# A change to a kernel

A Trainium2 kernel in raw Bass. Each change is traced through the code before it is run; then its result is given, and at the end why.

## The inputs

From the reference program:

~~~python
D_MODEL = 1024
BATCH = 1
SEQ = 256
DEPTH = 2
N_MIXERS = 2
N_A_LAYERS = (DEPTH + 1) // 2
N_B_LAYERS = DEPTH // 2
CHUNK = 128
GATE_WIDTH = D_MODEL
GATE_GROUPS = 8
GATE_GROUP_DIM = GATE_WIDTH // GATE_GROUPS
WINDOW_DILATIONS = ((128, 1), (512, 4), (2048, 16))
N_DIL_GROUPS = len(WINDOW_DILATIONS)
ATT_HEADS = 8
HEAD_DIM = 64
ATT_WIDTH = ATT_HEADS * HEAD_DIM
N_BUCKETS = 32
MAX_EXACT = N_BUCKETS // 2
REL_MAX_DISTANCE = max(w for w, _ in WINDOW_DILATIONS)
D_FF = 4 * D_MODEL
EPS = 1e-6
NEG_INF = -1e30
CHUNK_2 = 64
POOL_WINDOWS = (2, 4, 8, 16)
N_POOL_GROUPS = len(POOL_WINDOWS)
POOL_GROUP_DIM = D_MODEL // N_POOL_GROUPS
CONV_WIDTH = 3
D_FF_2 = ((8 * D_MODEL // 3 + 255) // 256) * 256
N_SUB = 3
N_MOD = 3
RMS_EPS = 1e-6
N_POOL_LAYERS = (DEPTH + 1) // 2
N_CONV_LAYERS = DEPTH // 2
_drawn_inputs = setup_inputs
def setup_inputs(seed=0):
    out = dict(first_inputs(seed))
    for name, value in second_inputs(seed + 1).items():
        if name != "x":
            out[name + "_2"] = value
    return out
def setup_inputs(seed=0):
    import zlib
    import numpy as np
    out = dict(_drawn_inputs(seed))
    spreads = {}
    factors = {'a_ln_b': 4.474}
    for name, (base, spread) in spreads.items():
        noise = np.random.default_rng([zlib.crc32(name.encode()), seed]).standard_normal(out[name].shape)
        drawn = base * np.exp(spread * noise) if base else spread * noise
        out[name] = __import__('jax').numpy.asarray(drawn.astype(out[name].dtype))
    for name, factor in factors.items():
        out[name] = (out[name] * factor).astype(out[name].dtype)
    return out
~~~

## The kernel

This version passes the check below. Parts that the changes do not touch are left out, as marked.

~~~python
from contextlib import ExitStack
import math
import numpy as np
import concourse.bass as bass
from concourse import mybir
ALU = mybir.AluOpType
ACT = mybir.ActivationFunctionType
AX_X = mybir.AxisListType.X
F32 = mybir.dt.float32
F32R = mybir.dt.float32r
P = 128
D = 1024
KT = D // P
TOKENS = 256
TT = TOKENS // P
SLAB = 2048
UPK = 4
UPN = SLAB // UPK
DOWNK = SLAB // D
RING = 5
LEAD = 3
FILL = 4
# ... lines 23 to 27 left out
COLS = D // 2
MLP_CHUNKS = D_FF // UPN
FFN_CHUNKS = D_FF_2 // HALF
HEADS = 8
HD = 64
WINDOWS = ((128, 1), (512, 4), (2048, 16))
NG = len(WINDOWS)
# ... lines 35 to 40 left out
GROUPS = 8
ADA_COLS = 9 * D
ADA_UNITS = ADA_COLS // UPN
POOL_WINDOWS = (2, 4, 8, 16)
# ... lines 45 to 51 stand in the diff
ADA_AT = {"mlp0": 0, "qkv": MLP_CHUNKS, "mlp1": MLP_CHUNKS + 4, "ffn0": ADA_UNITS + 2, "ffn1": ADA_UNITS + FFN_CHUNKS - 1}
def ada_steps(first, last):
    return 8 * (1 + max(ADA_ORDER.index(u) for u in range(first, last + 1)))
MODS = {"mlp1": (0,), "ffn0": (1, 2), "ffn1": (3,), "ffn2": (4, 5)}
# ... lines 56 to 88 left out
        self.slab, self.up, self.tr, self.split, self.norm = slab, up, tr, split, norm
# ... lines 90 to 94 left out
    m, q = divmod(c - 2, MOD_FILLS)
    return (MODS[name][m], q) if 0 <= m < len(MODS.get(name, ())) else (None, None)
def plan():
    def fused(name, slabs, chunks):
# ... lines 99 to 107 stand in the diff
        ("attn", 0, 0, 6 * PAIRS, 0, 0),
        ("attn_out", 2, 0, 0, 0, 0),
        fused("mlp1", 4, MLP_CHUNKS),
        ("final1", 0, 0, 0, 0, 1),
# ... lines 112 to 120 left out
    at, c = {}, [0, 0, 0, 0, 0]
    for name, *n in parts:
        at[name] = Phase(*c)
# ... lines 124 to 126 left out
def build(nc, x, mix_norm_g, mlp_norm_g, final_norm_g, a_w_in, a_ln_g, a_ln_b, a_w_s, a_b_s, a_w_out,
# ... lines 128 to 130 left out
    at = plan()
    N_SLABS = at["end"].slab
    ctx = ExitStack()
    with ctx:
        def sb(name, shape, dt=F32):
            return ctx.enter_context(nc.sbuf_tensor(name, shape, dt))
        def sem(name):
            return ctx.enter_context(nc.semaphore(name))
        raw_at = -(-nc.sbuf_base // 32) * 32
        raw = sb("raw", [P, RING, SLAB])
        w_lo = nc.alloc_sbuf_tensor_at("w_lo", [P, RING, SLAB], F32R, offset=raw_at)
        w_hi = sb("w_hi", [P, RING, SLAB], F32R)
        ada_raw = sb("ada_raw", [P, 2, SLAB])
        ada_acc = sb("ada_acc", [P, ADA_COLS])
        res = sb("res", [P, TT, D])
        xn = sb("xn", [P, TT, D])
# ... lines 147 to 150 left out
        mid = sb("mid", [P, TT, UPN])
        pre = sb("pre", [P, TT, UPN])
        hT_hi = sb("hT_hi", [P, 4, TOKENS], F32R)
        hT_lo = sb("hT_lo", [P, 4, TOKENS], F32R)
        flip = sb("flip", [P, 2, P])
# ... lines 156 to 161 stand in the diff
        msq = sb("msq", [P, TT])
        rstd = sb("rstd", [P, TT])
        neg_half = sb("neg_half", [P, 1])
        mod_sum = sb("mod_sum", [P, 2 * KT])
        mod = sb("mod", [P, 3, 2 * KT])
        gain = sb("gain", [P, 3, KT])
        den = sb("den", [P, 2 * HEADS])
        rden = sb("rden", [P, 2 * HEADS])
        nmx = sb("nmx", [P, 2 * HEADS])
        stats = sb("stats", [P, TT, 2, 6])
        mv = sb("mv", [P, TT, 2])
        region = sb("region", [P, 9232])
        g_u = region[:, 0:2048].rearrange("p (t n) -> p t n", t=TT)
        g_v = region[:, 2048:4096].rearrange("p (t n) -> p t n", t=TT)
        ln_g = region[:, 4096:5120]
        ln_b = region[:, 5120:6144]
# ... lines 178 to 183 stand in the diff
        mask_sb = ada_acc[0:N_BUCKETS + 1, tail:ADA_COLS].rearrange("p (g n) -> p g n", g=NG)
        bias_v = ada_acc[0:HEADS, tail:ADA_COLS]
        bias_t = ada_acc[:, 5 * D:8 * D].rearrange("p (b e g n) -> p b e g n", b=2, e=2, g=NG)
        qkT = region[:, 0:6144].rearrange("p (f n) -> p f n", f=24)
# ... lines 188 to 194 left out
        uT = region[:, 5120:5120 + KT * (TOKENS + 2)].rearrange("p (k n) -> p k n", k=KT)
        conv = region[:, 7184:7184 + KT * TOKENS].rearrange("p (k n) -> p k n", k=KT)
        up_ps = ctx.enter_context(nc.psum_tensor("up_ps", [P, TT, UPN], F32))
        acc = ctx.enter_context(nc.psum_tensor("acc", [P, TT, D], F32))
# ... lines 199 to 211 stand in the diff
        up0_ready, acc_ready = sem("up0_ready"), sem("acc_ready")
        tr_ready, tr_hi, tr_read = sem("tr_ready"), sem("tr_hi"), sem("tr_read")
        y_half, xT_ready = sem("y_half"), sem("xT_ready")
        res_ready, sumsq_ready, rstd_ready = ([sem(f"{n}{t}") for t in range(TT)]
                                              for n in ("res_ready", "sumsq_ready", "rstd_ready"))
        xn_ready = sem("xn_ready")
        msq_ready = sem("msq_ready")
        gelu_done, relu_done, mlp_mid = sem("gelu_done"), sem("relu_done"), sem("mlp_mid")
        var_ready, ln_rstd, vn_ready, mix_ready, gated = (sem("var_ready"), sem("ln_rstd"), sem("vn_ready"),
                                                          sem("mix_ready"), sem("gated"))
        cond_ready = sem("cond_ready")
        bias_ps_ready, bias_sb_ready = sem("bias_ps_ready"), sem("bias_sb_ready")
        qkv_copied = sem("qkv_copied")
        score_ready, logit_ready, prob_ready = sem("score_ready"), sem("logit_ready"), sem("prob_ready")
        norm_ready, bank_shared = sem("norm_ready"), sem("bank_shared")
        pv_ready, o_hi, o_lo = sem("pv_ready"), sem("o_hi"), sem("o_lo")
        silu_done, ffn_mid = sem("silu_done"), sem("ffn_mid")
        mod_ready = sem("mod_ready")
        gate_ps_ready, gate_ready = sem("gate_ps_ready"), sem("gate_ready")
        pool_landed, sums_ready, pool_hi, pool_lo = sem("pool_landed"), sem("sums_ready"), sem("pool_hi"), sem("pool_lo")
        means_ready, means_scaled, pool_moved = sem("means_ready"), sem("means_scaled"), sem("pool_moved")
        conv_copied, u_ready, conv_hi, conv_lo = sem("conv_copied"), sem("u_ready"), sem("conv_hi"), sem("conv_lo")
        conv_step = sem("conv_step")
        dve_step = sem("dve_step")
# ... lines 236 to 243 stand in the diff
        ffn_view = lambda r: r.rearrange("p (k h n) -> p k h n", k=UPK, h=2)
        def up_src(w, s, col):
            return w[s * 512:(s + 1) * 512, bass.ds(col, UPN)].rearrange("(k p) n -> p k n", p=P)
# ... lines 247 to 257 left out
        def probs_of(t, e):
            c0 = (0, 2 * NG * P)[t] + e * NG * P * (t + 1)
# ... lines 260 to 264 left out
        def turned_of(p, e, k):
            flat = ada_raw[:, p % 2, :]
            if k == 0:
                return flat[:, e * NG * TOKENS:(e + 1) * NG * TOKENS].rearrange("p (g n) -> p g n", g=NG)
            if e == 0:
                return flat[:, 2 * NG * TOKENS:2 * NG * TOKENS + NG * P].rearrange("p (g n) -> p g n", g=NG)
# ... lines 271 to 287 stand in the diff
                    sp.wait_ge(slab_used, g - RING + 1)
                dst = view(raw[:, slot, :])
                for h in range(2):
                    if len(src.shape) == 4:
                        part = (slice(None), slice(None), h)
# ... lines 293 to 299 stand in the diff
                v = w[s * 512:(s + 1) * 512, :].rearrange("(k p) (h n) -> p k h n", p=P, h=2)
                return v[:, :, :, bass.ds(col, HALF)]
            g = at["gate_in"].slab
            for n, chunk in enumerate((2, 3, 0, 1)):
# ... lines 304 to 310 stand in the diff
                    sp.dma_start(mask_sb, masks).then_inc(mask_landed, 16)
            for k in range(4):
                load(g, down_src(a_w_out[0], k * DOWNK * P), down_view)
                g += 1
            def mlp(name, layer):
# ... lines 316 to 327 left out
            sp.wait_ge(bias_sb_ready, 1)
            sp.dma_start(bias_rows.rearrange("(h n) -> h n", h=HEADS), bias_v).then_inc(bias_stored, 16)
# ... lines 330 to 334 left out
            sp.wait_ge(bias_stored, 16)
# ... lines 336 to 338 left out
            for h in range(HEADS):
                if h >= 4 and h % 2 == 0:
                    sp.wait_ge(logit_ready, 2 * h - 4)
                load_bias(sp, h)
            mlp("mlp1", 1)
            sp.wait_ge(xn_ready, 4 * XN["mlp1"] + 4)
            sp.dma_start(gF, final_norm_g.rearrange("(a n) -> a n", a=1).to_broadcast([P, D])).then_inc(gF_landed, 16)
            def gate_rows(layer):
                if layer:
                    sp.wait_ge(res_ready[1], 2 * NORM["ffn2"])
                for s in range(3):
                    sp.dma_start(gate_B[:, s, :], ada_b_2[layer:layer + 1, (3 * s + 2) * D:(3 * s + 3) * D]
                                 .to_broadcast([P, D])).then_inc(row_landed, 16)
# ... lines 352 to 366 left out
            sp.dma_start(pool_w, means).then_inc(pool_landed, 16)
            sp.dma_start(ps_B, pool_scale_2.to_broadcast([P, D])).then_inc(ps_landed, 16)
# ... lines 369 to 382 left out
            sp.dma_start(gF, final_g_2.rearrange("(a n) -> a n", a=1).to_broadcast([P, D])).then_inc(gF_landed, 16)
            for t in range(TT):
                for c in range(2):
                    sp.wait_ge(xn_ready, 4 * XN["final2"] + 2 * t + c + 1)
                    sp.dma_start(out[0, t * P:(t + 1) * P, c * COLS:(c + 1) * COLS], xn[:, t, c * COLS:(c + 1) * COLS])\
                        .then_inc(out_stored, 16)
            sp.wait_ge(out_stored, 32 * TT)
        @block.gpsimd
        def _(pool):
            nc.gpsimd.memset(flip[:, :, :], 0.0).then_inc(consts_ready, 1)
            nc.gpsimd.memset(ones[:, :], 1.0).then_inc(consts_ready, 1)
            nc.gpsimd.memset(neg_half[:, :], -0.5).then_inc(consts_ready, 1)
            pool.wait_ge(consts_ready, 3)
            nc.gpsimd.memset(rel[N_BUCKETS:N_BUCKETS + 1, :], 1.0).then_inc(consts_ready, 1)
            pool.wait_ge(consts_ready, 4)
            nc.gpsimd.affine_select(out=ident, in_=ident, compare_op=ALU.not_equal, fill=1.0, base=0,
# ... lines 399 to 407 stand in the diff
            def root_of(src, by, op, t, ready):
                nc.gpsimd.tensor_scalar(msq[:, t:t + 1], src, by, EPS, op, ALU.add).then_inc(msq_ready, 1)
                scaled[0] += 1
                pool.wait_ge(msq_ready, scaled[0])
                inverse_root(msq[:, t:t + 1], rstd[:, t:t + 1], ready)
            def norm(n, t):
                pool.wait_ge(sumsq_ready[t], 2 * n + 2)
# ... lines 415 to 420 stand in the diff
            for names in (("mlp0",), ("qkv",), ("mlp1",), ("final1", "ffn0"), ("pool",), ("ffn1",), ("ffn2",),
                          ("conv_in",), ("ffn3",), ("final2",)):
                for t in range(TT):
                    for name in names:
                        norm(NORM[name], t)
        @block.scalar
        def _(act):
# ... lines 428 to 435 stand in the diff
                act.wait_ge(tr_ready, tr + 1)
                src = tr_ps[:, tr % 2, 0:dst.shape[1] * P].rearrange("p (f n) -> p f n", n=P)
                nc.scalar.activation(dst, src, ACT.Copy).then_inc(tr_hi, 1)
            def squares(n, t):
# ... lines 440 to 452 stand in the diff
                        k = b * FILL + q
                        scale, bias = gain_of(k)
                        dst, src = xn[:, t, k * P:(k + 1) * P], tr_ps[:, fill % 2, q * P:(q + 1) * P]
                        if bias is None:
                            a = nc.scalar.activation(dst, src, ACT.Copy, scale=scale)
                        else:
                            a = nc.scalar.activation(dst, src, ACT.Identity, bias=bias, scale=scale)
                        if q == FILL // 2 - 1:
                            a.then_inc(y_half, 1)
                    a.then_inc(tr_read, 1)
            def enter(name, gain_of, before=(), after=(), sub=None):
                norms = [NORM[name]] if name != "ffn0" else [NORM["final1"], NORM["ffn0"]]
                for g in before:
                    ahead(g)
                for n in norms:
                    squares(n, 0)
                if sub is not None:
                    act.wait_ge(mod_ready, sub + 1)
                if gain_of is not None:
                    norm_out(name, 0, gain_of)
                for n in norms:
                    squares(n, 1)
                if gain_of is not None:
# ... lines 476 to 481 stand in the diff
            def load_ada(u, s):
                layer, unit = divmod(ADA_ORDER[u], ADA_UNITS)
                if u:
# ... lines 485 to 510 stand in the diff
            for n in range(NORM_FILLS):
                t, b = divmod(n, KT // FILL)
# ... lines 513 to 518 stand in the diff
                unit0 = ADA_AT[name]
                def hidden(c, t, g):
                    if t == 0:
                        act.wait_ge(up0_ready, p.up + c + 1)
                    else:
                        act.wait_ge(slab_used, g + 2)
                    nc.scalar.activation(pre[:, t, :], up_ps[:, t, :], ACT.Relu).then_inc(relu_done, 1)
                    act.wait_ge(relu_done, 2 * (m0 + c) + t + 1)
                    nc.scalar.activation(mid[:, t, :], pre[:, t, :], ACT.Square).then_inc(mlp_mid, 1)
# ... lines 528 to 549 left out
                ahead(g + 1)
                transposed(0)
                for c in range(1, MLP_CHUNKS):
                    step(c, g + 4 * c - 2)
# ... lines 554 to 560 stand in the diff
                g = p.slab + 2 * c
                if c == 0:
                    load_ada(ADA_AT["qkv"], 0)
                load_ada(ADA_AT["qkv"] + (c + 1) // 2, (c + 1) % 2)
                ahead(g)
                for t in range(TT):
# ... lines 567 to 570 left out
                    nc.scalar.activation(stage[c % 3][:, t, 0:UPN], up_ps[:, t, :], ACT.Copy).then_inc(qkv_copied, 1)
# ... lines 572 to 698 left out
            for c in range(6):
# ... lines 700 to 709 left out
                if c == 4:
                    for k in range(KT):
                        act.wait_ge(tr_ready, at["conv_out"].tr + k + 1)
                        nc.scalar.activation(uT[:, k, CONV_W - 1:], tr_ps[:, (at["conv_out"].tr + k) % 2, 0:TOKENS],
                                             ACT.Copy).then_inc(tr_read, 1)
# ... lines 715 to 717 left out
            for k in range(0, KT, 2):
                act.wait_ge(tr_read, at["conv_out"].tr + KT + k + 2)
                nc.scalar.activation(xT_hi[:, k:k + 2, :], conv[:, k:k + 2, :], ACT.Copy).then_inc(conv_hi, 1)
# ... lines 721 to 726 left out
        def _(dve):
            steps = [0]
            def own(ins):
                ins.then_inc(dve_step, 1)
                steps[0] += 1
                dve.wait_ge(dve_step, steps[0])
            def split_lo(n):
                if n < N_SLABS:
                    slot = n % RING
# ... lines 736 to 741 stand in the diff
                dve.wait_ge(tr_hi, h + 1)
                src = tr_ps[:, tr % 2, 0:lo.shape[1] * P].rearrange("p (f n) -> p f n", n=P)
                nc.vector.tensor_tensor(lo, src, hi.bitcast(F32), ALU.subtract).then_inc(tr_read, 1)
            def scale_tokens(n, t):
                dve.wait_ge(rstd_ready[t], n + 1)
                for c in range(2):
                    cols = slice(c * COLS, (c + 1) * COLS)
                    nc.vector.tensor_scalar(xn[:, t, cols], res[:, t, cols], rstd[:, t:t + 1], None, ALU.mult)\
                        .then_inc(xn_ready, 1)
            def norm_split(name, t, ks=range(0, KT, 2)):
                for k in ks:
                    fill = (KT // FILL) * t + k // FILL
                    if k % FILL == 0:
                        dve.wait_ge(y_half, NORM_FILLS * XT[name] + fill + 1)
                    else:
                        dve.wait_ge(tr_read, at[name].tr + fill + 1)
                    src = xn[:, t, k * P:(k + 2) * P].rearrange("p (k n) -> p k n", n=P)
                    hi, lo = xT_hi[:, k:k + 2, t * P:(t + 1) * P], xT_lo[:, k:k + 2, t * P:(t + 1) * P]
                    own(nc.vector.tensor_copy(hi, src))
                    nc.vector.tensor_tensor(lo, src, hi.bitcast(F32), ALU.subtract).then_inc(xT_ready, 1)
            def enter(name, products, before=(), after=(), last_norm=None):
                for c in range(2):
                    products(0, c)
                for g in before:
                    ahead(g)
                if last_norm is not None:
                    last_norm(0)
                    for c in range(2):
                        products(1, c)
                scale_tokens(NORM[name], 0)
                if last_norm is None:
                    products(1, 0)
                if name in XT:
                    norm_split(name, 0, (0, 2))
                if last_norm is None:
                    products(1, 1)
                else:
                    last_norm(1)
                if name in XT:
                    norm_split(name, 0, (4, 6))
                scale_tokens(NORM[name], 1)
                if name in XT:
                    norm_split(name, 1)
                for g in after:
                    ahead(g)
# ... lines 787 to 800 left out
            def mod_sums(name, c):
# ... lines 802 to 804 left out
                fill = mod_fill(at[name], name, c)
                dve.wait_ge(tr_ready, fill + 1)
                nc.vector.tensor_reduce(mod_sum[:, q * FILL:(q + 1) * FILL],
                                        tr_ps[:, fill % 2, :].rearrange("p (f n) -> p f n", n=P),
                                        AX_X, ALU.add).then_inc(tr_read, 1)
# ... lines 810 to 812 left out
                dve.wait_ge(tr_read, fill + 1)
                b = adabT[:, layer, s * 3 * KT:s * 3 * KT + 2 * KT]
                own(nc.vector.tensor_tensor(mod[:, s, :], mod_sum[:, :], b, ALU.add))
                r0 = ROWS["norm"][0] + KT * sub
# ... lines 817 to 820 left out
            def residual(g, product, gate=None, sub=None):
                def products(t, c):
# ... lines 823 to 828 left out
                    cols = slice(c * COLS, (c + 1) * COLS)
                    src = acc[:, t, cols]
                    if gate is not None:
                        own(nc.vector.scalar_tensor_tensor(out=xn[:, t, cols], in0=src, scalar=gate,
                                                           in1=gate_B[:, sub % 3, cols], op0=ALU.mult, op1=ALU.mult))
                        src = xn[:, t, cols]
# ... lines 835 to 858 stand in the diff
                        .then_inc(bias_sb_ready, 1)
                ahead(g + 1)
                if c < 2:
                    for t in range(TT):
                        dve.wait_ge(gelu_done, 2 * c + t + 1)
                        a = nc.vector.bn_stats(out=stats[:, t, c, :], in_=g_v[:, t, c * UPN:(c + 1) * UPN])
                        own(a)
                if c == 1:
                    for t in range(TT):
                        a = nc.vector.bn_aggr(out=mv[:, t, :], in_=stats[:, t, :, :])
                        a.then_inc(var_ready, 1)
                if c == 2:
                    dve.wait_ge(ln_landed, 32)
                    for t in range(TT):
                        dve.wait_ge(ln_rstd, t + 1)
                        own(nc.vector.tensor_scalar(g_v[:, t, :], g_v[:, t, :], mv[:, t, 0:1], rstd[:, t:t + 1],
                                                    ALU.subtract, ALU.mult))
                        own(nc.vector.tensor_tensor(g_v[:, t, :], g_v[:, t, :], ln_g, ALU.mult))
                        nc.vector.tensor_tensor(g_v[:, t, :], g_v[:, t, :], ln_b, ALU.add).then_inc(vn_ready, 1)
                g += 2
            dve.wait_ge(gelu_done, 8)
            b0 = ROWS["bs"][0]
            for t in range(TT):
                dve.wait_ge(mix_ready, t + 1)
                for q in range(GROUPS):
                    cols = slice(q * P, (q + 1) * P)
# ... lines 885 to 895 left out
            dve.wait_ge(cond_ready, 1)
            def mlp(name):
# ... lines 898 to 985 left out
            def final(name, dst, t, ready):
                dve.wait_ge(rstd_ready[t], NORM[name] + 1)
                for c in range(2):
                    cols = slice(c * COLS, (c + 1) * COLS)
# ... lines 990 to 1084 left out
            for c in range(6):
                ahead(g)
                if c // 2 == 1:
                    for t in range(TT):
                        cols = slice((c % 2) * UPN, (c % 2 + 1) * UPN)
# ... lines 1090 to 1096 left out
                if c == 4:
                    w0 = ROWS["convw"][0]
                    for j in reversed(range(CONV_W)):
                        for k in range(KT):
                            tap = vecT[:, w0 + KT * j + k:w0 + KT * j + k + 1]
                            if j == CONV_W - 1:
                                dve.wait_ge(tr_read, q.tr + k + 1)
                                a = nc.vector.tensor_scalar(conv[:, k, :], uT[:, k, j:j + TOKENS], tap, None, ALU.mult)
                            else:
                                dve.wait_ge(conv_step, KT * (CONV_W - 2 - j) + k + 1)
# ... lines 1107 to 1113 left out
            dve.wait_ge(conv_step, CONV_W * KT)
            def conv_split(k):
                dve.wait_ge(conv_hi, k // 2 + 1)
                nc.vector.tensor_tensor(xT_lo[:, k:k + 2, :], conv[:, k:k + 2, :], xT_hi[:, k:k + 2, :].bitcast(F32),
                                        ALU.subtract).then_inc(conv_lo, 1)
            for k in range(KT):
                tr = q.tr + KT + k
                dve.wait_ge(tr_ready, tr + 1)
                nc.vector.tensor_tensor(conv[:, k, :], conv[:, k, :], tr_ps[:, tr % 2, 0:TOKENS], ALU.mult)\
                    .then_inc(tr_read, 1)
# ... lines 1124 to 1138 left out
        def _(pe):
            def mm(dst, a, b, start=False, stop=False):
                return nc.tensor.matmul(dst, a, b, start=start, stop=stop, skip_group_check=True)
            def up_tile(g, s, t, qs=range(UPK), x0=None):
                slot = g % RING
# ... lines 1144 to 1149 stand in the diff
                    mm(up_ps[:, t, :], xT_hi[:, k, a], w_hi[:, slot, b], start=(k == 0))
                    mm(up_ps[:, t, :], xT_hi[:, k, a], w_lo[:, slot, b])
                    last = mm(up_ps[:, t, :], xT_lo[:, k, a], w_hi[:, slot, b], stop=(k == KT - 1))
                return last
            def up_chunk(g, free=None, between=None):
                for s in range(2):
                    pe.wait_ge(lo_ready, g + s + 1)
# ... lines 1157 to 1165 left out
            def down_tile(g, t, hi, lo, k0, start, cs=range(2), stop=False):
                slot = g % RING
# ... lines 1168 to 1184 left out
            def down_slab(g, hi, lo, k0, start, ready=None):
                pe.wait_ge(lo_ready, g + 1)
                for t in range(TT):
                    if ready is not None:
                        pe.wait_ge(tr_read, ready[0] + (t + 1) * ready[1])
                    last = down_tile(g, t, hi, lo, k0, start)
                last.then_inc(slab_used, 1)
            def down_last(g, hi, lo, k0, start, ready=None, between=None, pairs=False):
                for t in range(TT):
                    if ready is not None:
                        pe.wait_ge(tr_read, ready[0] + (t + 1) * ready[1])
                    if t == 0:
                        pe.wait_ge(lo_ready, g + 1)
# ... lines 1198 to 1202 left out
                    else:
                        pe.wait_ge(lo_ready, g + 2)
# ... lines 1205 to 1208 left out
            def bank(tr):
                if tr >= 2:
                    pe.wait_ge(tr_read, tr - 1)
                return tr_ps[:, tr % 2, :]
            def turn(src, t, f0, n, tr, order=ident):
                dst = bank(tr)
                for q in range(n):
                    tile = src[:, t, (f0 + q) * P:(f0 + q + 1) * P]
                    last = nc.tensor.transpose(dst[:, q * P:(q + 1) * P], tile, order)
                last.then_inc(tr_ready, 1)
            def turn_tokens(src, f, tr):
                dst = bank(tr)
                for t in range(TT):
                    last = nc.tensor.transpose(dst[:, t * P:(t + 1) * P], src[:, t, f * P:(f + 1) * P], ident)
# ... lines 1223 to 1262 stand in the diff
                        while c0 < (n + 1) * VLEN:
                            c1 = min((n + 1) * VLEN, (c0 // 512 + 1) * 512)
                            last = mm(acc[0:HEADS, c0 // D, c0 % D:c0 % D + c1 - c0], rel[:, n * HEADS:(n + 1) * HEADS],
                                      mask_sb[:, n, c0 - n * VLEN:c1 - n * VLEN], start=True, stop=True)
                            c0 = c1
# ... lines 1268 to 1283 left out
            def modulation(name, c):
# ... lines 1285 to 1290 left out
                fill = mod_fill(at[name], name, c)
# ... lines 1292 to 1295 left out
                last.then_inc(tr_ready, 1)
            def gate(sub):
                s = sub % 3
                half = GATE_HALF[sub]
                pe.wait_ge(res_ready[half], 2 * NORM[GATE_SUMS[sub]])
# ... lines 1301 to 1307 left out
            def mlp(name, after, early=True):
# ... lines 1309 to 1397 left out
            def attend(pair):
# ... lines 1399 to 1401 left out
                for j in range(NG):
                    for k in range(TT):
                        for e in range(2):
                            n = GROUP_AT[e][j]
                            c0 = n * UPN + (2 * pair + e) * HD
# ... lines 1407 to 1421 left out
            def enter(name):
                for m in GATES.get(name, ())[:1]:
                    gate(m)
                turn_norm(name, 0)
            def ffn(name, after):
# ... lines 1427 to 1452 left out
                ready = mid_fill(p, name, c - 1)
# ... lines 1454 to 1473 left out
            def means(t, q):
                dst = means_of(q)
                for f in range(2):
                    tile = xn[:, t, (2 * q + f) * P:(2 * q + f + 1) * P]
                    c0 = f * TOKENS
# ... lines 1479 to 1496 left out
            slot = p.slab % RING
# ... lines 1498 to 1554 left out
~~~

## The check

Each version is built for the chip and then run in the instruction-level simulator with its race detector on. The run must end, and the outputs must be finite and agree with the reference within bounds. A version can fail by a data race, a semaphore race, a deadlock, NaN or inf, wrong values, a read of memory that it has not written, or a refusal by the build. The simulator fills memory that was never written with NaN and refuses most reads of bytes that still belong to an earlier tile.

## Change 1, to the kernel above

~~~diff
--- before.py
+++ after.py
@@ -45,7 +45,7 @@
 POOLS = len(POOL_WINDOWS)
 CONV_W = 3
 ROWS = {}
-for _name, _n in (("mix", 2 * KT), ("mlp", 2 * KT), ("norm", 6 * KT), ("convw", CONV_W * KT), ("bs", GROUPS), ("c", KT)):
+for _name, _n in (("mlp", 2 * KT), ("norm", 6 * KT), ("convw", CONV_W * KT), ("bs", GROUPS), ("c", KT)):
     ROWS[_name] = (sum(n for _, n in ROWS.values()), _n)
 N_ROWS = sum(n for _, n in ROWS.values())
 ADA_ORDER = [*range(10), 16, 17, *range(10, 16), *range(ADA_UNITS, 2 * ADA_UNITS)]
@@ -99,9 +99,9 @@
         fills = NORM_FILLS + TT * chunks + MOD_FILLS * len(MODS.get(name, ()))
         return name, slabs * chunks, chunks, fills, TT * chunks, 1
     parts = [
-        ("setup", 0, 0, 3, 0, 0),
+        ("setup", 0, 0, 1, 0, 0),
         ("gate_in", 8, 4, NORM_FILLS, 0, 1),
-        ("positions", 0, 0, GROUPS, 0, 0),
+        ("positions", 0, 0, 3 + GROUPS, 0, 0),
         ("gate_out", 4, 0, NORM_FILLS, NORM_FILLS, 0),
         fused("mlp0", 4, MLP_CHUNKS),
         ("qkv", 18, 9, NORM_FILLS + 6 * TT, 0, 1),
@@ -156,6 +156,7 @@
         ident = flip[:, 1, :]
         ones = sb("ones", [P, P])
         vecT = sb("vecT", [P, N_ROWS])
+        mixT = sb("mixT", [P, 2 * KT])
         adabT = sb("adabT", [P, 2, 72])
         cond = sb("cond", [P, KT])
         sumsq = sb("sumsq", [P, TT, 2])
@@ -178,6 +179,7 @@
         ws_raw = region[:, 6144:7168].rearrange("p (g n) -> p g n", g=GROUPS)
         ws_T = region[:, 7168:8192].rearrange("p (g n) -> p g n", g=GROUPS)
         rows = region[0:N_ROWS, 8192:8320]
+        mix_rows = region[0:2 * KT, 8576:8704]
         rows_b = region[0:72, 8320:8576].rearrange("p (l n) -> p l n", l=2)
         tail = ADA_COLS - NG * VLEN
         rel = ada_acc[0:N_BUCKETS + 1, tail - NG * HEADS:tail]
@@ -199,13 +201,16 @@
         tr_ps = ctx.enter_context(nc.psum_tensor("tr_ps", [P, 2, 512], F32))
         raw_landed = [sem(f"raw_landed{i}") for i in range(RING)]
         ada_landed = [sem(f"ada_landed{i}") for i in range(2)]
-        x_landed, small_landed = sem("x_landed"), sem("small_landed")
+        x_landed = [sem(f"x_landed{t}") for t in range(TT)]
+        first_landed = [sem(f"first_landed{h}") for h in range(2)]
+        mix_landed, small_landed = sem("mix_landed"), sem("small_landed")
         ln_landed, mask_landed = sem("ln_landed"), sem("mask_landed")
         bias_stored = sem("bias_stored")
         bias_landed = [sem(f"bias_landed{i}") for i in range(2)]
         row_landed, gF_landed, ps_landed = sem("row_landed"), sem("gF_landed"), sem("ps_landed")
         ws_landed = sem("ws_landed")
         out_stored = sem("out_stored")
+        part_hi, part_lo = sem("part_hi"), sem("part_lo")
         hi_ready, lo_ready, slab_used = sem("hi_ready"), sem("lo_ready"), sem("slab_used")
         ada_step = sem("ada_step")
         consts_ready, ws_masked = sem("consts_ready"), sem("ws_masked")
@@ -236,8 +241,8 @@
         block = ctx.enter_context(nc.Block())
         NORM = {n: at[n].norm for n in ("gate_in", "mlp0", "qkv", "mlp1", "final1", "ffn0", "pool", "ffn1", "ffn2",
                                         "conv_in", "ffn3", "final2")}
-        XN = {n: i for i, n in enumerate(n for n in NORM if n != "final1")}
-        XT = {n: i for i, n in enumerate(n for n in XN if n not in ("pool", "final2"))}
+        XN = {n: i for i, n in enumerate(n for n in NORM if n not in ("gate_in", "final1"))}
+        XT = {n: i for i, n in enumerate(n for n in NORM if n not in ("final1", "pool", "final2"))}
         SUBS = ["ffn0", "pool", "ffn1", "ffn2", "conv_in", "ffn3"]
         up_view = lambda r: r.rearrange("p (k n) -> p k n", k=UPK)
         down_view = lambda r: r.rearrange("p (k n) -> p k n", k=DOWNK)
@@ -271,17 +276,7 @@
             return pre[:, p % 2, 0:NG * P].rearrange("p (g n) -> p g n", g=NG)
         @block.sync
         def _(sp):
-            sp.dma_start(res[:, :, :], x.rearrange("b (t p) n -> p (b t) n", p=P)).then_inc(x_landed, 16)
-            srcs = {"mix": mix_norm_g.rearrange("l (k p) -> (l k) p", p=P),
-                    "mlp": mlp_norm_g.rearrange("l (k p) -> (l k) p", p=P),
-                    "norm": norm_g_2.rearrange("l s (k p) -> (l s k) p", p=P),
-                    "convw": conv_w_2.rearrange("j w (k p) -> (j w k) p", p=P),
-                    "bs": a_b_s[0],
-                    "c": c_2.rearrange("b (k p) -> (b k) p", p=P)}
-            for name, (r0, n) in ROWS.items():
-                sp.dma_start(rows[r0:r0 + n, :], srcs[name]).then_inc(small_landed, 16)
-            sp.dma_start(rows_b, ada_b_2.rearrange("l (k p) -> k l p", p=P)).then_inc(small_landed, 16)
-            sp.dma_start(ws_raw, a_w_s[0].rearrange("g t s -> t g s")).then_inc(ws_landed, 16)
+            sp.dma_start(res[:, 0, :], x[0, 0:P, :]).then_inc(x_landed[0], 16)
             def load(g, src, view):
                 slot = g % RING
                 if g >= RING:
@@ -293,7 +288,7 @@
                     else:
                         k = src.shape[1] // 2
                         part = (slice(None), slice(h * k, (h + 1) * k))
-                    sp.dma_start(dst[part], src[part]).then_inc(raw_landed[slot], 16)
+                    sp.dma_start(dst[part], src[part]).then_inc(raw_landed[slot] if g else first_landed[h], 16)
             def down_src(w, row):
                 return w[bass.ds(row, DOWNK * P), :].rearrange("(k p) n -> p k n", p=P)
             def ffn_src(w, s, col):
@@ -304,7 +299,10 @@
                 for s in range(2):
                     load(g, up_src(a_w_in[0], s, chunk * UPN), up_view)
                     g += 1
+                if n == 0:
+                    sp.dma_start(res[:, 1, :], x[0, P:TOKENS, :]).then_inc(x_landed[1], 16)
                 if n == 1:
+                    sp.dma_start(ws_raw, a_w_s[0].rearrange("g t s -> t g s")).then_inc(ws_landed, 16)
                     sp.dma_start(ln_g, a_ln_g.to_broadcast([P, D])).then_inc(ln_landed, 16)
                     sp.dma_start(ln_b, a_ln_b.to_broadcast([P, D])).then_inc(ln_landed, 16)
                     sp.dma_start(rel[0:N_BUCKETS, :], rel_bias).then_inc(mask_landed, 16)
@@ -399,9 +397,6 @@
                                     pattern=[[-1, P]], channel_multiplier=1).then_inc(consts_ready, 1)
             nc.gpsimd.affine_select(out=flip[:, 0, :], in_=flip[:, 0, :], compare_op=ALU.not_equal, fill=1.0,
                                     base=1 - P, pattern=[[1, P]], channel_multiplier=1).then_inc(consts_ready, 1)
-            pool.wait_ge(ws_landed, 16)
-            nc.gpsimd.affine_select(out=ws_raw, in_=ws_raw, compare_op=ALU.is_ge, fill=0.0, base=0,
-                                    pattern=[[0, GROUPS], [-1, P]], channel_multiplier=1).then_inc(ws_masked, 1)
             def inverse_root(src, dst, ready):
                 nc.gpsimd.tensor_tensor(dst, src, neg_half[:, 0:1], ALU.pow).then_inc(ready, 1)
             scaled = [0]
@@ -415,6 +410,9 @@
                 root_of(sumsq[:, t, 0:1], sumsq[:, t, 1:2], ALU.add, t, rstd_ready[t])
             for t in range(TT):
                 norm(0, t)
+            pool.wait_ge(ws_landed, 16)
+            nc.gpsimd.affine_select(out=ws_raw, in_=ws_raw, compare_op=ALU.is_ge, fill=0.0, base=0,
+                                    pattern=[[0, GROUPS], [-1, P]], channel_multiplier=1).then_inc(ws_masked, 1)
             for t in range(TT):
                 pool.wait_ge(var_ready, t + 1)
                 root_of(mv[:, t, 1:2], 1.0, ALU.mult, t, ln_rstd)
@@ -428,8 +426,16 @@
             def split_hi(n):
                 if n < N_SLABS:
                     slot = n % RING
-                    act.wait_ge(raw_landed[slot], 32 * (n // RING + 1))
+                    act.wait_ge(raw_landed[slot], 32 * (n // RING + (1 if slot else 0)))
                     nc.scalar.activation(w_hi[:, slot, :], raw[:, slot, :], ACT.Copy).then_inc(hi_ready, 1)
+            def part_of_hi(n, q):
+                if n == 0:
+                    act.wait_ge(first_landed[q // 2], 16)
+                else:
+                    act.wait_ge(raw_landed[n], 32)
+                cols = slice(q * UPN, (q + 1) * UPN)
+                nc.scalar.activation(w_hi[:, n, cols], raw[:, n, cols], ACT.Copy)\
+                    .then_inc(part_hi if q < UPK - 1 else hi_ready, 1)
             def ahead(g):
                 split_hi(g + LEAD)
             def hi_part(dst, tr):
@@ -440,13 +446,13 @@
                 for c in range(2):
                     if n:
                         act.wait_ge(res_ready[t], 2 * n + c - 1)
-                    elif (t, c) == (0, 0):
-                        act.wait_ge(x_landed, 16)
+                    elif c == 0:
+                        act.wait_ge(x_landed[t], 16)
                     cols = slice(c * COLS, (c + 1) * COLS)
-                    nc.scalar.activation(xn[:, t, cols], res[:, t, cols], ACT.Square, scale=D ** -0.5,
+                    nc.scalar.activation(xn[:, t, cols] if n else (mid, pre)[c][:, t, :], res[:, t, cols], ACT.Square, scale=D ** -0.5,
                                          accum_out=sumsq[:, t, c:c + 1]).then_inc(sumsq_ready[t], 1)
-            def norm_out(name, t, gain_of):
-                for b in range(KT // FILL):
+            def norm_out(name, t, gain_of, fills=range(KT // FILL)):
+                for b in fills:
                     fill = at[name].tr + (KT // FILL) * t + b
                     act.wait_ge(tr_ready, fill + 1)
                     for q in range(FILL):
@@ -476,6 +482,8 @@
                     norm_out(name, 1, gain_of)
                 for g in after:
                     ahead(g)
+            def mix(k):
+                return mixT[:, k:k + 1], None
             def vec(name, k):
                 r0 = ROWS[name][0]
                 return vecT[:, r0 + k:r0 + k + 1], None
@@ -485,26 +493,43 @@
                     act.wait_ge(ada_step, 8 * u - 4 + 4 * s)
                 act.dma_start(up_view(ada_raw[:, s, :]), up_src(ada_w_2[layer], s, unit * UPN))\
                     .then_inc(ada_landed[s], 16)
+            act.dma_start(mix_rows, mix_norm_g.rearrange("l (k p) -> (l k) p", p=P)).then_inc(mix_landed, 16)
+            act.wait_ge(consts_ready, 3)
+            nc.scalar.activation(den[:, 0:1], neg_half[:, 0:1], ACT.Gelu)
+            srcs = {"mlp": mlp_norm_g.rearrange("l (k p) -> (l k) p", p=P),
+                    "norm": norm_g_2.rearrange("l s (k p) -> (l s k) p", p=P),
+                    "convw": conv_w_2.rearrange("j w (k p) -> (j w k) p", p=P),
+                    "bs": a_b_s[0],
+                    "c": c_2.rearrange("b (k p) -> (b k) p", p=P)}
+            for name, (r0, n) in ROWS.items():
+                act.dma_start(rows[r0:r0 + n, :], srcs[name]).then_inc(small_landed, 16)
+            act.dma_start(rows_b, ada_b_2.rearrange("l (k p) -> k l p", p=P)).then_inc(small_landed, 16)
+            for b in range(KT // FILL):
+                norm_out("gate_in", 0, lambda k: mix(k), (b,))
+                part_of_hi(0, 2 * b)
+                part_of_hi(0, 2 * b + 1)
+            for q in range(UPK):
+                part_of_hi(1, q)
+            norm_out("gate_in", 1, lambda k: mix(k))
+            split_hi(2)
             squares(0, 0)
             squares(0, 1)
-            act.wait_ge(tr_read, 1)
-            c0 = ROWS["c"][0]
-            nc.scalar.activation(cond[:, :], vecT[:, c0:c0 + KT], ACT.Silu).then_inc(cond_ready, 1)
-            split_hi(0)
-            for t in range(TT):
-                norm_out("gate_in", t, lambda k: vec("mix", k))
-                split_hi(1 + t)
             g = at["gate_in"].slab
             for c in range(4):
-                ahead(g)
                 dst = (g_v, g_u)[c // 2]
                 for t in range(TT):
                     if t == 0:
+                        if c:
+                            ahead(g)
                         act.wait_ge(up0_ready, c + 1)
                     else:
+                        if c == 0:
+                            ahead(g)
                         act.wait_ge(slab_used, g + 2)
-                    nc.scalar.activation(dst[:, t, (c % 2) * UPN:(c % 2 + 1) * UPN], up_ps[:, t, :], ACT.Gelu)\
-                        .then_inc(gelu_done, 1)
+                    if c == 0:
+                        act.wait_ge(rstd_ready[t], 1)
+                    nc.scalar.activation(dst[:, t, (c % 2) * UPN:(c % 2 + 1) * UPN], up_ps[:, t, :], ACT.Gelu,
+                                         scale=rstd[:, t:t + 1]).then_inc(gelu_done, 1)
                 ahead(g + 1)
                 g += 2
             p = at["gate_out"]
@@ -513,6 +538,8 @@
                 hi_part(xT_hi[:, b * FILL:(b + 1) * FILL, t * P:(t + 1) * P], p.tr + n)
             for k in range(2):
                 ahead(p.slab + k)
+            c0 = ROWS["c"][0]
+            nc.scalar.activation(cond[:, :], vecT[:, c0:c0 + KT], ACT.Silu).then_inc(cond_ready, 1)
             def mlp(name):
                 p = at[name]
                 m0 = 0 if name == "mlp0" else MLP_CHUNKS
@@ -554,7 +581,7 @@
             last = lambda name: at[name].slab - 1
             enter("mlp0", lambda k: vec("mlp", k), [last("mlp0") - 1], [last("mlp0")])
             mlp("mlp0")
-            enter("qkv", lambda k: vec("mix", KT + k), [last("qkv") - 1], [last("qkv")])
+            enter("qkv", lambda k: mix(KT + k), [last("qkv") - 1], [last("qkv")])
             p = at["qkv"]
             stage = [mid, pre, xn]
             for c in range(6):
@@ -736,6 +763,14 @@
                     dve.wait_ge(hi_ready, n + 1)
                     nc.vector.tensor_tensor(w_lo[:, slot, :], raw[:, slot, :], w_hi[:, slot, :].bitcast(F32),
                                             ALU.subtract).then_inc(lo_ready, 1)
+            def part_of_lo(n, q):
+                if q < UPK - 1:
+                    dve.wait_ge(part_hi, (UPK - 1) * n + q + 1)
+                else:
+                    dve.wait_ge(hi_ready, n + 1)
+                cols = slice(q * UPN, (q + 1) * UPN)
+                nc.vector.tensor_tensor(w_lo[:, n, cols], raw[:, n, cols], w_hi[:, n, cols].bitcast(F32), ALU.subtract)\
+                    .then_inc(part_lo if q < UPK - 1 else lo_ready, 1)
             def ahead(g):
                 split_lo(g + LEAD)
             def lo_part(hi, lo, tr, h):
@@ -835,24 +870,32 @@
                     nc.vector.tensor_tensor(res[:, t, cols], res[:, t, cols], src, ALU.add).then_inc(res_ready[t], 1)
                 return products
             last = lambda name: at[name].slab - 1
-            for n, dst in ((0, vecT[:, :]), (1, adabT[:, 0, :]), (2, adabT[:, 1, :])):
-                dve.wait_ge(tr_ready, n + 1)
-                nc.vector.tensor_copy(dst, tr_ps[:, n % 2, 0:dst.shape[1]]).then_inc(tr_read, 1)
-            dve.wait_ge(tr_read, 3)
-            for t in range(TT):
-                scale_tokens(0, t)
-            split_lo(0)
-            for t in range(TT):
-                norm_split("gate_in", t)
-                split_lo(1 + t)
+            dve.wait_ge(tr_ready, 1)
+            nc.vector.tensor_copy(mixT[:, :], tr_ps[:, 0, 0:2 * KT]).then_inc(tr_read, 1)
+            norm_split("gate_in", 0, (0,))
+            part_of_lo(0, 0)
+            part_of_lo(0, 1)
+            norm_split("gate_in", 0, (2,))
+            part_of_lo(0, 2)
+            part_of_lo(0, 3)
+            norm_split("gate_in", 0, (4, 6))
+            for q in range(UPK):
+                part_of_lo(1, q)
+            norm_split("gate_in", 1)
+            split_lo(2)
             g = at["gate_in"].slab
             for c in range(4):
                 ahead(g)
                 if c == 1:
                     p = at["positions"]
+                    for n, dst in enumerate((vecT[:, :], adabT[:, 0, :], adabT[:, 1, :])):
+                        dve.wait_ge(tr_ready, p.tr + n + 1)
+                        nc.vector.tensor_copy(dst, tr_ps[:, (p.tr + n) % 2, 0:dst.shape[1]]).then_inc(tr_read, 1)
                     for q in range(GROUPS):
-                        dve.wait_ge(tr_ready, p.tr + q + 1)
-                        nc.vector.tensor_copy(ws_T[:, q, :], tr_ps[:, (p.tr + q) % 2, 0:P]).then_inc(tr_read, 1)
+                        tr = p.tr + 3 + q
+                        dve.wait_ge(tr_ready, tr + 1)
+                        nc.vector.tensor_copy(ws_T[:, q, :], tr_ps[:, tr % 2, 0:P]).then_inc(tr_read, 1)
+                    dve.wait_ge(tr_read, p.tr + 3)
                     dve.wait_ge(bias_ps_ready, 1)
                     nc.vector.tensor_copy(bias_v[:, 0:D], acc[0:HEADS, 0, :])
                     nc.vector.tensor_copy(bias_v[:, D:NG * VLEN], acc[0:HEADS, 1, 0:NG * VLEN - D])\
@@ -1144,6 +1187,11 @@
                 a = slice(t * P, (t + 1) * P)
                 for q in qs:
                     k = s * UPK + q
+                    if g < 2 and t == 0:
+                        if q < UPK - 1:
+                            pe.wait_ge(part_lo, (UPK - 1) * g + q + 1)
+                        else:
+                            pe.wait_ge(lo_ready, g + 1)
                     if x0 is not None and k % 2 == 0:
                         pe.wait_ge(xT_ready, x0 + KT // 2 * t + k // 2 + 1)
                     b = slice(q * UPN, (q + 1) * UPN)
@@ -1223,40 +1271,45 @@
                 last.then_inc(tr_ready, 1)
             def turn_norm(name, t):
                 for b in range(KT // FILL):
-                    pe.wait_ge(xn_ready, 4 * XN[name] + 2 * t + b + 1)
+                    if name == "gate_in":
+                        pe.wait_ge(x_landed[t], 16)
+                    else:
+                        pe.wait_ge(xn_ready, 4 * XN[name] + 2 * t + b + 1)
                     if (t, b) == (0, 0):
                         pe.wait_ge(tr_read, at[name].tr)
-                    turn(xn, t, b * FILL, FILL, at[name].tr + (KT // FILL) * t + b)
+                    turn(res if name == "gate_in" else xn, t, b * FILL, FILL, at[name].tr + (KT // FILL) * t + b)
             def first_chunk(name, turned=True):
                 g = at[name].slab
                 x0 = TT * KT // 2 * XT[name]
                 if not turned:
                     turn_norm(name, 0)
-                pe.wait_ge(lo_ready, g + 1)
+                if turned:
+                    pe.wait_ge(lo_ready, g + 1)
                 up_tile(g, 0, 0, x0=x0)
-                pe.wait_ge(lo_ready, g + 2)
+                if turned:
+                    pe.wait_ge(lo_ready, g + 2)
                 up_tile(g + 1, 1, 0, range(0, 2), x0)
                 turn_norm(name, 1)
                 up_tile(g + 1, 1, 0, range(2, UPK), x0).then_inc(up0_ready, 1)
                 up_tile(g, 0, 1, x0=x0).then_inc(slab_used, 1)
                 up_tile(g + 1, 1, 1, x0=x0).then_inc(slab_used, 1)
             pe.wait_ge(consts_ready, 6)
-            pe.wait_ge(small_landed, 16 * (len(ROWS) + 1))
-            for n, src in ((0, rows), (1, rows_b[:, 0, :]), (2, rows_b[:, 1, :])):
-                if n >= 2:
-                    pe.wait_ge(tr_read, n - 1)
-                w = src.shape[0]
-                nc.tensor.transpose(tr_ps[:, n % 2, 0:w], src, ident[0:w, 0:w]).then_inc(tr_ready, 1)
+            pe.wait_ge(mix_landed, 16)
+            nc.tensor.transpose(tr_ps[:, 0, 0:2 * KT], mix_rows, ident[0:2 * KT, 0:2 * KT]).then_inc(tr_ready, 1)
             g = at["gate_in"].slab
             first_chunk("gate_in", turned=False)
             for c in range(1, 4):
                 up_chunk(g + 2 * c, free=(gelu_done, 2 * (c - 1) + 1))
                 if c == 1:
                     p = at["positions"]
+                    pe.wait_ge(small_landed, 16 * (len(ROWS) + 1))
+                    pe.wait_ge(tr_read, p.tr)
+                    for n, src in enumerate((rows, rows_b[:, 0, :], rows_b[:, 1, :])):
+                        w = src.shape[0]
+                        nc.tensor.transpose(bank(p.tr + n)[:, 0:w], src, ident[0:w, 0:w]).then_inc(tr_ready, 1)
                     pe.wait_ge(ws_masked, 1)
-                    pe.wait_ge(tr_read, p.tr)
                     for q in range(GROUPS):
-                        nc.tensor.transpose(bank(p.tr + q)[:, 0:P], ws_raw[:, q, :], ident).then_inc(tr_ready, 1)
+                        nc.tensor.transpose(bank(p.tr + 3 + q)[:, 0:P], ws_raw[:, q, :], ident).then_inc(tr_ready, 1)
                     pe.wait_ge(mask_landed, 32)
                     for n in range(NG):
                         c0 = n * VLEN
~~~

### Trace

1. Hunks, in order.
- `ROWS` loses "mix"; `N_ROWS` is 16+48+24+8+8 = 104.
- `plan`: setup has 1 fill, positions 3+8.
- New `mixT`, and `mix_rows = region[0:16, 8576:8704]`.
- Semaphores: `x_landed` per tile, `first_landed`, `mix_landed`, `part_hi`, `part_lo`.
- `XN` drops gate_in; `XT` is built from `NORM`.
- SP: x is loaded in two pieces, the small loads leave SP, slab 0 signals `first_landed`, and `ws_raw` moves to n == 1.
- Pool: the `ws_raw` mask moves after `norm(0, t)`.
- ACT: partial splits, squares into `mid`/`pre`, small DMAs, a dummy Gelu, Gelu with `scale=rstd[:, t:t+1]`, `cond` later.
- DVE: `part_of_lo`, the mixT copy, vecT/adabT copies moved to c == 1, no `scale_tokens(0, t)`.
- PE: per-part waits, transposes of `res`, setup transposes moved to positions.

2. Space in `region`: `ws_T` ends at 8192, `rows` is 8192:8320, `rows_b` 8320:8576, `mix_rows` 8576:8704, inside 9232. They do not overlap. `mixT` adds 64 bytes per partition.

3. Does the first fill sequence run? PE transposes `mix_rows` after `mix_landed` 16 into bank 0, giving tr_ready 1. DVE copies to `mixT`, giving tr_read 1. at["gate_in"].tr is 1, so `turn_norm` waits for tr_read 1 and x_landed[0], then turns `res` into banks 1 and 0 (tr 1, 2). `bank(2)` waits for tr_read 1, the release of bank 0. ACT's `norm_out` waits for tr_ready 2 and reads `mixT`; the chain DVE copy, tr_read 1, PE, tr_ready 2 orders that read. For t=1 the fills are tr 3 and 4, with `bank(3)` waiting for tr_read 2 and `bank(4)` for 3. The last fill leaves tr_read at 5, which is p.tr for positions.

4. Can the partial splits hang? ACT: fill 0, slab 0 parts 0 and 1, fill 1, parts 2 and 3, slab 1 parts 0..3, then the t=1 fills. PE: both t=0 fills, slab 0 at t=0, slab 1 parts 0 and 1, then the t=1 turns. DVE: split k=0 and 2, with lo parts between, k=4 and 6, slab 1, then t=1. `part_hi` counts 1..3 for slab 0 and 4..6 for slab 1; DVE waits for `(UPK - 1) * n + q + 1`, the same numbers. The fourth part uses hi_ready 1 and then 2, so `split_hi(2)` makes 3 and DVE's `split_lo(2)` waits for 3. PE's `part_lo` numbers agree: 1, 2, 3, then 4, 5, 6, with lo_ready 1 and 2 for q=3. Nothing waits on a later item of its own chain.

5. Does slot 0's `raw_landed` still count correctly? Slab 0 signals only `first_landed[h]`, 16 each. Slab 5 is the first on raw_landed[0], reaching 32, and `32 * (n // RING + (1 if slot else 0))` at n=5 is 32. Slab 6, slot 1, waits for 64, as two slabs make. `part_of_hi(1, q)` waits for raw_landed[1] 32. These agree. Each of slab 0's halves covers parts 0-1 or 2-3, and `first_landed[q // 2]` picks the half.

6. `squares(0, t)` writes `mid` and `pre`, 512 columns each, equal to `COLS`; its only needed result is `sumsq`. It waits for `x_landed[t]`. Pool's `norm(0, t)` waits for sumsq_ready[t] 2 and raises rstd_ready[t] to 1. In c=0 ACT waits for rstd_ready[t] 1 before its Gelu, after issuing squares itself, so there is no hang. A [P,1] scale pointer is legal for an ACTIVATE per the Trainium skill's page "ScalarE: Activation LUTs".

7. Is moving the norm scale after the matmul sound? `up_ps[:, t, :]` has tokens on partitions, the gain is per feature before the matmul, and `rstd[:, t:t+1]` is per token. The algebra is right if rstd holds the input norm's value in all four chunks.

8. Does `rstd` hold it for all four chunks? `root_of` ends with `inverse_root(msq[:, t:t+1], rstd[:, t:t+1], ready)`, and Pool uses it again for the gate's layer norm:
`pool.wait_ge(var_ready, t + 1)` / `root_of(mv[:, t, 1:2], 1.0, ALU.mult, t, ln_rstd)`.
So Pool overwrites rstd[:, 0] and rstd[:, 1] with the layer norm's inverse root. `var_ready` comes from `bn_aggr` in DVE's c == 1, after gelu_done 3 and 4, meaning after the chunks c=0 and 1 that fill `g_v`. ACT still has c=2 and 3 to run, each with `scale=rstd[:, t:t+1]`. In the old text this Gelu did not read rstd, and the scaling by the norm's rstd was done in `scale_tokens` before the matmuls.

9. Is ACT's c=2 read ordered with Pool's write by anything? ACT at c=2 runs `ahead(4)`, which is split_hi(7) waiting on raw_landed[2]; SP loads slab 7 after slab_used 3, a PE signal. Then ACT waits for up0_ready 3. PE raises that after gelu_done 3 and lo_ready 5 and 6; DVE made lo slab 4 in c=0's `ahead(1)` and slab 5 in c=1's `ahead(2)`, both before bn_aggr. PE's positions transposes rest on tr_read and `ws_masked`, and Pool's mask precedes the layer norm roots in its order. None of these goes through `ln_rstd`, and `act.wait_ge(rstd_ready[t], 1)` stands only under `if c == 0`. In the other direction Pool waits only on var_ready and msq_ready, which say nothing of c=2's reads.

10. Does c=3 rescue the order? PE's c=3 needs lo_ready 7 and 8. Slab 7 is DVE's c=2 `ahead(4)`, issued before `dve.wait_ge(ln_rstd, t + 1)`. No order again. DVE is the only printed waiter on `ln_rstd`. So four Gelu reads (c=2, 3 by t=0, 1) are concurrent with Pool's two writes. If Pool's write comes first, as it may since the matmuls of c=2 take time, `g_u` is also scaled by the wrong statistic.

11. Remaining places. `vecT` copies at c == 1: PE waits for small_landed 96 (5 ROWS + 1), `bank(5)` to `bank(7)`, then the eight ws_T fills at p.tr + 3 + q; DVE reads the same indices, then waits for tr_read p.tr + 3. `cond` reads vecT after hi_part's tr_ready waits, whose PE transposes follow those tr_read values. `mlp0` now has XN 0, matching no gate_in increments of xn_ready. The dummy Gelu waits for consts_ready 3, which the three memsets alone meet, because the fourth waits for 3. The slab-0 and slab-1 waits in `first_chunk` are replaced inside `up_tile`.

12. Weighing: the counts and the new pipeline close. The reuse of `rstd` by the layer norm while ACT still scales chunks 2 and 3 by it does not. The pair of accesses is unordered on every schedule, so the race detector should report it, ahead of the wrong values that would follow in the final comparison. The forecast is a data race on `rstd` between Pool and ACT.

Verdict before the run: it fails with a data race (chance of passing: 3 in 100).

### Result

The version failed with a data race.

~~~text
RaceCondition: Single-core race (core 0)
READ(rstd) without proper synchronization with prior op WRITE(rstd) which is Pool instruction #18, but this READ is only synchronized with Pool instructions through #16.
Prior Instruction I-856 :  PL TensorTensor wait:S[msq_ready]>=3 out=[dt.float32@rstd_set:[[2, 128], [1, 1]]] in=[dt.float32@msq_set:[[2, 128], [1, 1]], dt.float32@neg_half_set:[[1, 128], [1, 1]]] op=AluOpType.pow  update:S[ln_rstd]++1
Current Instruction I-1025 : ACT Activation wait:S[up0_ready]>=3 out=[dt.float32@region_set:[[9232, 128], [1, 512]]] in=[dt.float32@up_ps_set:[[1024, 128], [1, 512]], 0, dt.float32@rstd_set:[[2, 128], [1, 1]], 0] func=ActivationFunctionType.Gelu  update:S[gelu_done]++1
~~~

## Trying a fix

Step 8 of the trace found this fault. Pool's write I-856, `update:S[ln_rstd]++1`, is the layer norm's; ACT's read I-1025, `wait:S[up0_ready]>=3`, is c=2, t=0. The layer norm needs another destination: the spent variance slot `mv[:, t, 1:2]` fits, without new space.

~~~diff
--- before.py
+++ after.py
@@ -416,5 +416,8 @@
             for t in range(TT):
                 pool.wait_ge(var_ready, t + 1)
-                root_of(mv[:, t, 1:2], 1.0, ALU.mult, t, ln_rstd)
+                nc.gpsimd.tensor_scalar(msq[:, t:t + 1], mv[:, t, 1:2], 1.0, EPS, ALU.mult, ALU.add).then_inc(msq_ready, 1)
+                scaled[0] += 1
+                pool.wait_ge(msq_ready, scaled[0])
+                inverse_root(msq[:, t:t + 1], mv[:, t, 1:2], ln_rstd)
             for names in (("mlp0",), ("qkv",), ("mlp1",), ("final1", "ffn0"), ("pool",), ("ffn1",), ("ffn2",),
                           ("conv_in",), ("ffn3",), ("final2",)):
@@ -915,5 +918,5 @@
                     for t in range(TT):
                         dve.wait_ge(ln_rstd, t + 1)
-                        own(nc.vector.tensor_scalar(g_v[:, t, :], g_v[:, t, :], mv[:, t, 0:1], rstd[:, t:t + 1],
+                        own(nc.vector.tensor_scalar(g_v[:, t, :], g_v[:, t, :], mv[:, t, 0:1], mv[:, t, 1:2],
                                                     ALU.subtract, ALU.mult))
                         own(nc.vector.tensor_tensor(g_v[:, t, :], g_v[:, t, :], ln_g, ALU.mult))
~~~

`rstd` now keeps the input norm's value through all eight Gelus. Pool replaces a variance only after `var_ready` and its own `msq_ready` wait, and DVE reads the root after `ln_rstd`. The next write of `rstd` follows the next norm's squares. No count or allocation changes. The first race may have hidden a fault in the moved setup transposes or in left-out lines; the traced counts make a pass likely. Chance of passing: 83 in 100.

The patched version passed the check.

The check found no second fault behind the race; the patched version was not run on a chip. The patch cures the fault: the later Gelus keep the input norm's root, and no wait is added. It gives up the layer norm's variance, overwritten in `mv[:, t, 1:2]`, which no printed line reads afterwards, and it repeats the body of `root_of` inline.

## Why change 1 failed

The rule is that a conflicting write and read on two engines must be ordered by semaphores, and the detector enforces it. A wait for a value's first readiness orders the read after that write, not before the next one.

In the first kernel Pool's second write of `rstd` was harmless: Gelu did not read it, and `scale_tokens` read it on DVE before the matmuls, hence before `var_ready`. A chip could be harmed too (not run): the Trainium skill's architecture page says the engines run in parallel and synchronize only through semaphores, so the inputs of the Gelus that fill `g_u` could be scaled by the layer norm's root.

The trace in hindsight. The forecast of the trace was right, and by the true cause. Step 8 decided it, and steps 9 and 10 searched for an ordering edge and found none. The c=2 read at t=1 and both reads of c=3 are not named by the message, but follow from the same waits. Step 9 leans partly on `up_chunk`, whose later lines are left out, and step 11's `cond` check on PE's `gate_out` transposes, also left out. The patched version keeps the rest of the change, so the check found no fault in the split counts, moved transposes and `cond` placement as they stand together.

To carry over. When a change makes an engine read a buffer later than before, list every later write of that buffer and check that each read that needs the old value is ordered before it; a wait on the value's first readiness does not protect it from being overwritten.
